# Two-block forward pass with recurrence, attention, spatial gating and feed-forward layers

A Trainium2 kernel in Tile, and a series of changes to it. Each change is traced through the code, then its result is given.

Weights stream in `PLAN` order through three `raw` slots. ScalarE rounds each chunk to an F32R high part `h`, VectorE subtracts to get the low part `l`, and TensorE forms each product from three matmuls. PSUM is two pools of four one-bank tiles: `acc` for statistics and long accumulations, `wk` for short-lived products. RMS statistics come from `squares`, `stat_mm` and `rpow`, are broadcast over half a bank by `bcast_mm`, and are applied to products afterwards by `mulR`. Much element-wise work is written as generators that `rounds` advances between weight chunks, and the framework's tracked dependencies supply every semaphore.

## The inputs

The reference program's inputs, by name, type and shape:

~~~text
x: float32 [1, 256, 1024]
norm_mix_g: float32 [1, 1024]
w_in: float32 [1, 1024, 7168]
b_merge: float32 [1, 2048]
rel_table: float32 [1, 16, 257]
w_attn_out: float32 [1, 1024, 1024]
conv_w: float32 [1, 4, 1024]
conv_b: float32 [1, 1024]
w_rg_r: float32 [1, 16, 64, 64]
b_rg_r: float32 [1, 1024]
w_rg_i: float32 [1, 16, 64, 64]
b_rg_i: float32 [1, 1024]
rg_lambda: float32 [1, 1024]
w_rnn_out: float32 [1, 1024, 1024]
w_o: float32 [1, 1024, 1024]
norm_ffn_g: float32 [1, 1024]
w_ffn_in: float32 [1, 1024, 5632]
w_ffn_out: float32 [1, 2816, 1024]
final_norm_g: float32 [1024]
ffn_norm_2: float32 [2, 2, 1024]
ffn_w_in_2: float32 [2, 2, 1024, 5632]
ffn_w_out_2: float32 [2, 2, 2816, 1024]
mix_norm_2: float32 [2, 1024]
a_w_in_2: float32 [1, 1024, 4096]
a_ln_g_2: float32 [1, 2048]
a_ln_b_2: float32 [1, 2048]
a_w_s_2: float32 [1, 8, 128, 128]
a_b_s_2: float32 [1, 8, 128]
a_w_out_2: float32 [1, 2048, 1024]
kv_norm_2: float32 [1024]
w_kv_2: float32 [1024, 512]
b_w_q_2: float32 [1, 1024, 1024]
b_w_o_2: float32 [1, 1024, 1024]
final_norm_2: float32 [1024]
~~~

## The kernel

This version passes the check below. Parts that the changes do not touch are left out, as marked.

~~~python
import numpy as np
import concourse.bacc as bacc
import concourse.bass as bass
import concourse.tile as tile
from concourse import mybir
from concourse.bass_utils import run_bass_kernel_spmd
from concourse.masks import make_identity
F32 = mybir.dt.float32
F32R = mybir.dt.float32r
BF16 = mybir.dt.bfloat16
AF = mybir.ActivationFunctionType
ALU = mybir.AluOpType
AX = mybir.AxisListType.X
PSUM = bass.MemoryType.PSUM
S = 256
D = 1024
FF = 2816
NJ = FF // 128
NEG = -1e30
NB = 8
LA = NB - 1
NRAW = 3
def ffn_plan(n):
    w, o = f"{n}_in", f"{n}_out"
    g = [[("K", w, kp, (0, NJ, 1, NJ + 1)) for kp in pair] for pair in ((0, 1), (2, 3))]
    for kind, i in ffn_order():
        if kind == "G":
            g.append([("A", w, i), ("A", w, NJ + i)])
        else:
            g.append([("R", o, 2 * i), ("R", o, 2 * i + 1)])
    return g
def ffn_order():
    seq, j, r = [("G", 2), ("G", 3), ("G", 4), ("R", 0)], 5, 1
    while j < NJ:
        for _ in range(2):
            if j < NJ:
                seq.append(("G", j))
                j += 1
        seq.append(("R", r))
        r += 1
    return seq + [("R", i) for i in range(r, NJ // 2)]
def kplan(w, cts):
    return [[("K", w, kp, cts) for kp in pair] for pair in ((0, 1), (2, 3))]
def aplan(w, cts):
    return [[("A", w, cts[i]), ("A", w, cts[i + 1])] for i in range(0, len(cts), 2)]
def rplan(w, n):
    return [[("R", w, i), ("R", w, i + 1)] for i in range(0, n, 2)]
# ... lines 48 to 72 left out
PLAN = make_plan()
PARAMS = [
# ... lines 75 to 78 left out
OFF = {}
NPAR = 0
# ... lines 81 to 83 left out
class Builder:
    def __init__(self, tc, dram, pools):
        self.tc, self.nc, self.dram = tc, tc.nc, dram
        self.cp, self.rawp, self.hlp, self.accp, self.wkp = pools
        self.ci = 0
        self.preps = 0
        self.loads = 0
        self.raw = {}
        self.hl = {}
        self.gens = []
        self.R = None
        self.rcol = None
    @property
    def gi(self):
        return self.ci // 2
    def take(self):
        h, l = self.hl.pop(self.ci)
        spec = PLAN[self.ci // 2][self.ci % 2]
        self.ci += 1
        return h, l, spec
    def sb(self, name, shape, dt=F32):
        return self.cp.tile(shape, dt, tag=name, name=name)
    def wk(self):
        return self.wkp.tile([128, 2, 256], F32, tag="wk", name="wk")
    def acc(self):
        return self.accp.tile([128, 2, 256], F32, tag="acc", name="acc")
    def load(self):
        g = self.loads
        if g >= len(PLAN):
            return
        self.loads += 1
        self.raw[g] = self.rawp.tile([128, 2048], F32, tag="raw", name="raw")
        self.nc.sync.dma_start(self.raw[g], self.dram["w"][g])
        if g == 4:
            self.nc.sync.dma_start(self.gw, self.dram["gates"])
    def prep(self, pieces=1):
        n = self.preps
        g, c = divmod(n, 2)
        if g >= len(PLAN):
            return
        self.preps += 1
        nc = self.nc
        raw = self.raw[g][:, c * 1024:(c + 1) * 1024]
        h = self.hlp.tile([128, 1024], F32R, tag="h", name="h")
        l = self.hlp.tile([128, 1024], F32R, tag="l", name="l")
        w = 1024 // pieces
        for i in range(pieces):
            s = slice(i * w, (i + 1) * w)
            nc.scalar.activation(h[:, s], raw[:, s], AF.Copy)
            nc.vector.tensor_tensor(l[:, s], raw[:, s], h[:, s].bitcast(F32), op=ALU.subtract)
        self.hl[n] = (h, l)
        if c == 1:
            del self.raw[g]
            if self.loads < g + 1 + NRAW:
                self.load()
    def spawn(self, gen):
        self.gens.append(gen)
    def start(self, gen):
        next(gen)
        self.gens.append(gen)
    def refill(self):
        ahead = LA if self.ci > 12 else 4
        for _ in range(2):
            if self.preps < self.ci + ahead:
                self.prep()
    def rounds(self, n=2):
        for _ in range(n):
            keep = []
            for g in self.gens:
                try:
                    next(g)
                    keep.append(g)
                except StopIteration:
                    pass
            self.gens = keep
    def drain(self):
        while self.gens:
            self.rounds(1)
    def group(self, kinds, emit, mid=None, end=None, late=False):
        g = self.gi
        assert tuple(c[0:2] for c in PLAN[g]) == kinds, (g, PLAN[g], kinds)
        for c, hook in ((0, mid), (1, end)):
            emit(c, *self.take())
            if hook:
                hook()
            self.rounds()
            if c or not late:
                self.refill()
    def mm(self, out, lhsT, rhs, start, stop):
        self.nc.tensor.matmul(out, lhsT, rhs, start=start, stop=stop, skip_group_check=True)
    def mm3(self, out, wh, wl, xh, xl, start, stop):
        self.mm(out, wh, xh, start, False)
        self.mm(out, wh, xl, False, False)
        self.mm(out, wl, xh, False, stop)
    def pe_k(self, h, l, kp, xs, outs):
        XH, XL = xs
        order = [(kk, o) for kk in range(2) for o in range(4)]
        if kp == 3:
            order = [(kk, o) for o in range(4) for kk in range(2)]
        for kk, o in order:
            k = 2 * kp + kk
            s = slice(kk * 512 + o * 128, kk * 512 + o * 128 + 128)
            self.mm3(outs[o], h[:, s], l[:, s], XH[:, k, :], XL[:, k, :],
                     start=(k == 0 and o % 2 == 0), stop=(k == 7))
    def pe_a(self, h, l, xs, out, first):
        XH, XL = xs
        for k in range(8):
            s = slice(k * 128, k * 128 + 128)
            self.mm3(out, h[:, s], l[:, s], XH[:, k, :], XL[:, k, :], start=(first and k == 0), stop=(k == 7))
    def pe_r(self, h, l, zh, zl, accs, first, last):
        for o in range(8):
            s = slice(o * 128, o * 128 + 128)
            self.mm3(accs[o // 2][:, o % 2, :], h[:, s], l[:, s], zh, zl,
                     start=(first and o % 2 == 0), stop=last)
    def pe_nat(self, h, l, kp, xs, banks):
        XH, XL = xs
        for kk in range(2):
            k = 2 * kp + kk
            s = slice(kk * 512, kk * 512 + 512)
            for t in range(2):
                ts = slice(t * 128, t * 128 + 128)
                out = banks[t].rearrange("p a b -> p (a b)")
                self.mm(out, XH[:, k, ts], h[:, s], k == 0, False)
                self.mm(out, XH[:, k, ts], l[:, s], False, False)
                self.mm(out, XL[:, k, ts], h[:, s], False, k == 7)
    def par(self, name, i, n=1):
        return self.P[:, OFF[name] + i:OFF[name] + i + n]
    def split_h(self, p, src, g, xs):
        for f in range(2):
            k = 2 * p + f
            self.nc.scalar.activation(xs[0][:, k, :], src[p][:, f, :], AF.Copy, scale=self.par(*g(k)))
    def split_l(self, p, src, g, xs):
        for f in range(2):
            k = 2 * p + f
            self.nc.vector.scalar_tensor_tensor(
                xs[1][:, k, :], src[p][:, f, :], self.par(*g(k)), xs[0][:, k, :].bitcast(F32),
                op0=ALU.mult, op1=ALU.subtract)
    def squares(self, src, dst):
        nc = self.nc
        for p in range(4):
            nc.scalar.activation(dst[p], src[p], AF.Square)
        for p in range(1, 4):
            nc.vector.tensor_tensor(dst[0], dst[0], dst[p], op=ALU.add)
    def stat_mm(self, acc, st, col, first):
        for t in range(2):
            for f in range(2):
                self.mm(st[:, 0, col + t:col + t + 1], acc[:, f, t * 128:(t + 1) * 128], self.ones[:, 0:1],
                        start=(first and t == 0 and f == 0), stop=(f == 1))
    def rpow(self, dst, src):
        self.nc.gpsimd.tensor_tensor(dst, src, self.mhalf[:, 0:src.shape[1]], op=ALU.pow)
    def bcast_mm(self, bank, half, col, start):
        for t in range(2):
            self.mm(bank[:, half, t * 128:(t + 1) * 128], col[:, t:t + 1].to_broadcast([128, 128]), self.ident,
                    start and t == 0, True)
    def stats_a(self, pool=None, kv=False):
        nc = self.nc
        self.st = (pool or self.acc)()
        self.R, self.rcol = (self.Rkv, self.rckv) if kv else (self.Rt, self.rc)
        self.stat_mm(self.sq[0], self.st, 0, True)
        nc.vector.tensor_scalar(self.v2, self.st[:, 0, 0:2], 1.0 / D, 1e-6, op0=ALU.mult, op1=ALU.add)
        self.rpow(self.rcol, self.v2)
    def stats_b(self):
        self.bcast_mm(self.st, 1, self.rcol, False)
        self.nc.scalar.activation(self.R, self.st[:, 1, :], AF.Copy)
    def Rpair(self):
        return self.R.unsqueeze(1).to_broadcast([128, 2, 256])
    def mulR(self, dst, bank):
        self.nc.vector.tensor_tensor(dst, bank, self.Rpair(), op=ALU.mult)
    def hl_split(self, src, zh, zl):
        self.nc.scalar.activation(zh, src, AF.Copy)
        self.nc.vector.tensor_tensor(zl, src, zh.bitcast(F32), op=ALU.subtract)
    def resid(self, p, bank, scale):
        if scale == 1.0:
            self.nc.vector.tensor_tensor(self.X[p], bank, self.X[p], op=ALU.add)
        else:
            self.nc.vector.scalar_tensor_tensor(self.X[p], bank, scale, self.X[p], op0=ALU.mult, op1=ALU.add)
    def setup(self):
        nc, dram = self.nc, self.dram
        self.P = self.sb("par", [128, NPAR])
        self.X = [self.sb(f"x{p}", [128, 2, 256]) for p in range(4)]
        self.XS = (self.sb("xh", [128, 8, 256], F32R), self.sb("xl", [128, 8, 256], F32R))
        self.RR = [self.sb(f"rr{i}", [128, 8, 256], F32R) for i in range(4)]
        self.SA = self.sb("sa", [128, 8 * 259])
        self.SL = {c: self.sb("s" + c, [128, 2048]) for c in "bcdfgh"}
        self.ident = self.sb("ident", [128, 128])
        self.ones = self.sb("ones", [128, 128])
        self.mhalf = self.sb("mhalf", [128, 2])
        self.Rt = self.sb("rt", [128, 256])
        self.R1 = self.sb("r1t", [128, 256])
        self.Rkv = self.sb("rkv", [128, 256])
        self.rckv = self.sb("rckv", [128, 2])
        self.v2 = self.sb("v2", [128, 2])
        self.rc = self.sb("rc", [128, 2])
        self.tiny = self.sb("tiny", [128, 1])
        self.c8 = self.sb("c8", [128, 8])
        self.nc8 = self.sb("nc8", [128, 8])
        self.half = self.sb("half", [128, 24])
        self.sq = self.view("b", 4)
        nc.scalar.dma_start(self.P, dram["par"])
        x_load = lambda p: nc.sync.dma_start(self.X[p], dram["x"][:, 2 * p:2 * p + 2, :])
        x_load(0)
        self.warm_up()
        for g in range(2):
            t = self.rawp.tile([128, 2048], F32, tag="raw", name="raw")
            for c in range(2):
                if 2 * g + c:
                    x_load(2 * g + c)
                n = 512 if 2 * g + c == 0 else 1024
                for o in range(c * 1024, (c + 1) * 1024, n):
                    nc.sync.dma_start(t[:, o:o + n], dram["w"][g, :, o:o + n])
            self.raw[g] = t
        self.loads = 2
        self.load()
        self.gw = self.SL["h"].rearrange("p (a b) -> p a b", b=128)
        make_identity(nc, self.ident)
        nc.gpsimd.memset(self.ones, 1.0)
        nc.gpsimd.memset(self.mhalf, -0.5)
        nc.gpsimd.memset(self.tiny, 2.0 ** -115)
    def warm_up(self):
        nc = self.nc
        nc.vector.memset(self.SL["c"][:, 0:64], 0.0)
        junk = self.SL["c"][:, 0:64].bitcast(BF16)
        bank = self.wk()
        for _ in range(48):
            self.mm(bank[:, 0, 0:128], junk, junk, True, True)
        nc.scalar.preload_act_table_set("exp_and_others")
    def view(self, c, n):
        t = self.SL[c]
        w = 2048 // n
        return [t[:, i * w:(i + 1) * w].rearrange("p (a b) -> p a b", b=256) for i in range(n)]
    def start_k(self, kinds, outs, mids=None):
        for gi in range(2):
            self.group(kinds, lambda c, h, l, s: self.pe_k(h, l, s[2], self.XS, outs))
    def block1(self):
        nc, dram = self.nc, self.dram
        SA, SL, RR = self.SA, self.SL, self.RR
        g = lambda k: ("norm_mix_g", k)
        for p in range(4):
            self.split_h(p, self.X, g, self.XS)
            self.split_l(p, self.X, g, self.XS)
            self.prep(2 if p == 0 else 1)
        self.squares(self.X, self.sq)
        xr = SA.rearrange("p (a b) -> p a b", b=259)
        nc.gpsimd.memset(xr[:, :, 0:3], 0.0)
        gw = self.gw
        xc = SL["b"].rearrange("p (a b) -> p a b", b=256)
        rt = SL["c"].rearrange("p (a b) -> p a b", b=256)
# ... lines 331 to 337 left out
        def xr_ev(bank, p):
            self.mulR(xr[:, 2 * p:2 * p + 2, 3:259], bank)
            yield
        def a_group(dst_ev, first=None, hold=False):
            bank = self.wk()
            self.group((w, w), lambda c, h, l, s: self.pe_a(h, l, self.XS, bank[:, c, :], c == 0), mid=first,
                       end=None if hold else lambda: self.spawn(dst_ev(bank)))
            return bank
        b.append(a_group(None, self.stats_a, hold=True))
        def first():
            self.stats_b()
            for p in range(3):
                self.spawn(xr_ev(b[p], p))
        a_group(lambda bk: xr_ev(bk, 3), first)
        self.spawn(self.lru(xr, xc, rt, it, gr, gb, ga, gw))
        def mul_ev(dst, p):
            def f(bank):
                self.mulR(dst[:, 2 * p:2 * p + 2, :], bank)
                yield
            return f
# ... lines 358 to 363 left out
        V = SL["c"].rearrange("p (t c) -> p t c", c=1024)
        for cg in range(2):
            banks = [self.wk(), self.wk()]
            def v_ev(banks=banks, cg=cg):
                for t in range(2):
                    nc.scalar.activation(V[:, t, cg * 512:(cg + 1) * 512], banks[t].rearrange("p a b -> p (a b)"),
                                         AF.Copy, scale=self.rcol[:, t:t + 1])
                    yield
# ... lines 372 to 376 left out
        PT = self.carve("b", 1024, 2, 384) + self.carve("d", 1536, 1, 384) + self.carve("f", 1536, 1, 384)
# ... lines 378 to 380 left out
        OH, OL = RR[2], RR[3]
# ... lines 382 to 400 left out
            def bias_add(h):
                nc.vector.scalar_tensor_tensor(ss[h], sps[h][:, 0:384], 0.125, bt[:, h, :], op0=ALU.mult, op1=ALU.add)
            def maxes(h):
                nc.vector.tensor_reduce(sm[h][:, 0:1], ss[h][:, 0:128], AX, ALU.max, negate=True)
                nc.vector.tensor_reduce(sm[h][:, 1:2], ss[h][:, 128:384], AX, ALU.max, negate=True)
            def exps(h):
                nc.scalar.activation(ss[h][:, 0:128], ss[h][:, 0:128], AF.Exp, bias=sm[h][:, 0:1],
                                     accum_out=sm[h][:, 2:3])
                nc.scalar.activation(ss[h][:, 128:384], ss[h][:, 128:384], AF.Exp, bias=sm[h][:, 1:2],
                                     accum_out=sm[h][:, 3:4])
            def norm(h):
                nc.vector.reciprocal(sm[h][:, 4:6], sm[h][:, 2:4])
                nc.vector.tensor_scalar(ss[h][:, 0:128], ss[h][:, 0:128], sm[h][:, 4:5], None, op0=ALU.mult)
                nc.scalar.activation(ss[h][:, 128:384], ss[h][:, 128:384], AF.Copy, scale=sm[h][:, 5:6])
# ... lines 415 to 447 left out
        def qk_group(j):
            pool = self.wk if j in (0, 6, 7) else self.acc
            bank = self.wk()
            self.group((w, w), lambda c, h, l, s: self.pe_a(h, l, self.XS, bank[:, c, :], c == 0),
                       end=lambda: self.start(att(j, bank, pool, pool)),
                       late=True)
# ... lines 454 to 459 left out
        def yb_ev():
            for p in range(4):
                sl = slice(2 * p, 2 * p + 2)
                nc.vector.scalar_tensor_tensor(gb[:, sl, :], gb[:, sl, :], 1.0, accs[p], op0=ALU.add, op1=ALU.mult)
                if p % 2:
                    yield
# ... lines 466 to 469 left out
        MH, ML = RR[0], RR[1]
# ... lines 471 to 473 left out
        def merge(p):
            sl = slice(2 * p, 2 * p + 2)
            nc.vector.scalar_tensor_tensor(ga[:, sl, :], ga[:, sl, :], 1.0, accs2[p], op0=ALU.add, op1=ALU.mult)
            nc.vector.tensor_tensor(ga[:, sl, :], ga[:, sl, :], gb[:, sl, :], op=ALU.add)
            nc.scalar.activation(MH[:, sl, :], ga[:, sl, :], AF.Copy)
        def merge_l(p):
            sl = slice(2 * p, 2 * p + 2)
            nc.vector.tensor_tensor(ML[:, sl, :], ga[:, sl, :], MH[:, sl, :].bitcast(F32), op=ALU.subtract)
# ... lines 482 to 484 left out
        for half in range(2):
            b = [self.wk(), self.wk()]
            outs = [b[0][:, 0, :], b[0][:, 1, :], b[1][:, 0, :], b[1][:, 1, :]]
            def fin(b=b, half=half):
                for i in range(2):
                    p = 2 * half + i
                    self.resid(p, b[i], 0.5)
                    self.split_h(p, self.X, gf, self.XS)
                for i in range(2):
                    self.split_l(2 * half + i, self.X, gf, self.XS)
# ... lines 495 to 499 left out
    def carve(self, c, off, n, w):
        return [self.SL[c][:, off + i * w:off + (i + 1) * w] for i in range(n)]
    def lru(self, xr, xc, rt, it, gr, gb, ga, gw):
        nc, P = self.nc, self.par
        SA, SL, RR = self.SA, self.SL, self.RR
        A2 = SA[:, 0:2048]
        def conv(k):
            nc.scalar.activation(xc[:, k, :], xr[:, k, 0:256], AF.Identity, bias=P("conv_b", k), scale=P("conv_w", k))
            for j in range(1, 4):
                nc.vector.scalar_tensor_tensor(xc[:, k, :], xr[:, k, j:j + 256], P("conv_w", 8 * j + k), xc[:, k, :],
                                               op0=ALU.mult, op1=ALU.add)
# ... lines 511 to 582 left out
        for k in range(8):
            nc.vector.tensor_tensor_scan(hh[:, k, :], aa[:, k, :], it[:, k, :], 0.0, op0=ALU.mult, op1=ALU.add)
            if k % 2:
                sl = slice(k - 1, k + 1)
                nc.scalar.activation(gr[:, sl, :], gr[:, sl, :], AF.Gelu_apprx_tanh)
                yield
        for p in range(4):
# ... lines 590 to 593 left out
            yield
        for gates, o in ((gb, 16), (ga, 8)):
            for k in range(8):
                nc.scalar.activation(gates[:, k, :], gates[:, k, :], AF.Tanh, bias=self.half[:, o + k:o + k + 1], scale=0.5)
                yield
                if o == 8:
                    yield
    def tail_group(self, name, ks, zf, accs, fin, fin_l):
        g = self.gi
        assert [c[:3] for c in PLAN[g]] == [("R", name, k) for k in ks], (PLAN[g], name, ks)
        hl = [self.take()[:2] for c in range(2)]
        self.rounds(1)
        for p in range(4):
            for o in (2 * p, 2 * p + 1):
                for i, k in enumerate(ks):
                    s = slice(o * 128, o * 128 + 128)
                    zh, zl = zf(k)
                    self.mm3(accs[p][:, o % 2, :], hl[i][0][:, s], hl[i][1][:, s], zh, zl, start=False, stop=(i == 1))
            fin(p)
            if p:
                fin_l(p - 1)
        fin_l(3)
        self.rounds(1)
        self.refill()
    def ffn(self, n, fin, fin_l, stats=None, nat=False):
        nc = self.nc
        a, r = ("A", f"{n}_in"), ("R", f"{n}_out")
        HH, HL = self.RR[0], self.RR[1]
        tmp = [self.SA[:, i * 512:(i + 1) * 512].rearrange("p (a b) -> p a b", b=256) for i in range(4)]
        def ev(j, bank):
            t = tmp[j % 4]
            self.mulR(t, bank)
            yield
            nc.scalar.activation(t[:, 0, :], t[:, 0, :], AF.Silu)
            yield
            nc.vector.tensor_tensor(t[:, 1, :], t[:, 0, :], t[:, 1, :], op=ALU.mult)
            yield
            self.hl_split(t[:, 1, :], HH[:, j % 8, :], HL[:, j % 8, :])
            yield
        b = [self.wk(), self.wk()]
        self.start_k((("K", f"{n}_in"),) * 2, [b[0][:, 0, :], b[0][:, 1, :], b[1][:, 0, :], b[1][:, 1, :]])
        sa, sbb = stats or (self.stats_a, self.stats_b)
        def first():
            sbb()
            for j in range(3):
                self.spawn(ev(j, b[j]))
        accs = None
        for kind, i in ffn_order():
            if kind == "G":
                bank = self.wk()
                if i == 2:
                    b.append(bank)
                self.group((a, a), lambda c, h, l, s: self.pe_a(h, l, self.XS, bank[:, c, :], c == 0),
                           mid={2: sa, 3: first}.get(i),
                           end=None if i == 2 else lambda: self.spawn(ev(i, bank)))
            elif i < NJ // 2 - 1:
                if accs is None:
                    accs = self.ffn_accs(nat)
                self.group((r, r), lambda c, h, l, s: (self.pe_rn if nat else self.pe_r)(
                    h, l, HH[:, s[2] % 8, :], HL[:, s[2] % 8, :], accs, not nat and s[2] == 0, False))
        zf = lambda k: (HH[:, k % 8, :], HL[:, k % 8, :])
        if nat:
            self.tail_nat(f"{n}_out", (NJ - 2, NJ - 1), zf, accs, fin)
        else:
            self.tail_group(f"{n}_out", (NJ - 2, NJ - 1), zf, accs, lambda p: fin(p, accs[p]), fin_l)
    def ffn_accs(self, nat):
        accs = [self.acc() for _ in range(4)]
        if nat:
            for b in range(4):
                t, cg = divmod(b, 2)
                for i in range(4):
                    k = 4 * cg + i
                    self.mm(accs[b][:, i // 2, (i % 2) * 128:(i % 2) * 128 + 128],
                            self.X[k // 2][:, k % 2, t * 128:(t + 1) * 128], self.ident2, i == 0, False)
        return accs
    def pe_rn(self, h, l, zh, zl, accs, first, last, banks=range(4)):
        for b in banks:
            t, cg = divmod(b, 2)
            out = accs[b].rearrange("p a b -> p (a b)")
            s, ts = slice(cg * 512, cg * 512 + 512), slice(t * 128, t * 128 + 128)
            self.mm(out, zh[:, ts], h[:, s], first, False)
            self.mm(out, zh[:, ts], l[:, s], False, False)
            self.mm(out, zl[:, ts], h[:, s], False, last)
    def tail_nat(self, name, ks, zf, accs, fin):
        g = self.gi
        assert [c[:3] for c in PLAN[g]] == [("R", name, k) for k in ks]
        hl = [self.take()[:2] for c in range(2)]
        self.rounds(1)
        for b in range(4):
            for i, k in enumerate(ks):
                self.pe_rn(hl[i][0], hl[i][1], *zf(k), accs, False, i == 1, (b,))
            fin(b, accs[b])
    def boundary(self, scale, g, xs=None):
        xs = xs or self.XS
        def fin(p, bank):
            self.resid(p, bank, scale)
            self.split_h(p, self.X, g, xs)
        def fin_l(p):
            self.split_l(p, self.X, g, xs)
        return fin, fin_l
    def block2(self):
        nc, dram, P = self.nc, self.dram, self.par
        SA, SL, RR = self.SA, self.SL, self.RR
        XG = self.view("c", 4)
        def fin(p, bank):
            self.resid(p, bank, 1.0)
            for f in range(2):
                k = 2 * p + f
                nc.vector.tensor_scalar(XG[p][:, f, :], self.X[p][:, f, :], P("final_norm_g", k), None, op0=ALU.mult)
            self.split_h(p, XG, lambda k: ("ffn_norm", k), self.XS)
        def fin_l(p):
            self.split_l(p, XG, lambda k: ("ffn_norm", k), self.XS)
        self.ffn("f0", fin, fin_l)
        sq2 = self.view("d", 4)
        self.squares(self.X, self.sq)
        self.squares(XG, sq2)
        r1c = self.sb("r1c", [128, 2])
        s2 = self.sb("s2", [128, 4])
        def sa():
            self.st = self.acc()
            self.R, self.rcol = self.Rt, self.rc
            self.stat_mm(self.sq[0], self.st, 0, True)
            self.stat_mm(sq2[0], self.st, 2, False)
            nc.vector.tensor_scalar(self.v2, self.st[:, 0, 0:2], 1.0 / D, 1e-6, op0=ALU.mult, op1=ALU.add)
            self.rpow(r1c, self.v2)
            nc.vector.tensor_tensor(s2[:, 2:4], self.st[:, 0, 2:4], r1c, op=ALU.mult)
            nc.vector.tensor_tensor(s2[:, 2:4], s2[:, 2:4], r1c, op=ALU.mult)
            nc.vector.tensor_scalar(s2[:, 2:4], s2[:, 2:4], 1.0 / D, 1e-6, op0=ALU.mult, op1=ALU.add)
            self.rpow(s2[:, 0:2], s2[:, 2:4])
            nc.vector.tensor_tensor(self.rc, s2[:, 0:2], r1c, op=ALU.mult)
        def sbb():
            self.stats_b()
            st1 = self.acc()
            self.bcast_mm(st1, 0, r1c, True)
            nc.scalar.activation(self.R1, st1[:, 0, :], AF.Copy)
            def mat():
                for p in range(4):
                    nc.vector.tensor_tensor(self.X[p], XG[p], self.R1.unsqueeze(1).to_broadcast([128, 2, 256]),
                                            op=ALU.mult)
                    yield
                    yield
            self.spawn(mat())
        fin, fin_l = self.boundary(0.5, lambda k: ("mix_norm", k))
        self.ffn("f1", fin, fin_l, stats=(sa, sbb))
        self.squares(self.X, self.sq)
        fin, fin_l = self.boundary(1.0, lambda k: ("ffn_norm", 8 + k))
        self.sgu(fin, fin_l)
        self.squares(self.X, self.sq)
        KX = (RR[2], RR[3])
        fin, fin_l = self.boundary(0.5, lambda k: ("ffn_norm", 16 + k))
        self.ffn("f2", fin, fin_l)
        self.squares(self.X, self.sq)
        def kv_split():
            for p in range(4):
                self.split_h(p, self.X, lambda k: ("kv_norm", k), KX)
                yield
                self.split_l(p, self.X, lambda k: ("kv_norm", k), KX)
                yield
        def sb3():
            self.stats_b()
            self.spawn(kv_split())
        fin, fin_l = self.boundary(0.5, lambda k: ("mix_norm", 8 + k))
        self.ffn("f3", fin, fin_l, stats=(lambda: self.stats_a(kv=True), sb3))
        self.squares(self.X, self.sq)
        Kt = SL["c"][:, 0:512].rearrange("p (a b) -> p a b", b=256)
        Vt = SL["c"][:, 512:1024].rearrange("p (t c) -> p t c", c=256)
        kb, vb = self.acc(), self.acc()
        def kv_emit(c, h, l, s):
            kp = s[2]
            XH, XL = KX
            for kk in range(2):
                k = 2 * kp + kk
                for o in range(2):
                    sl = slice(kk * 512 + o * 128, kk * 512 + o * 128 + 128)
                    self.mm3(kb[:, o, :], h[:, sl], l[:, sl], XH[:, k, :], XL[:, k, :], k == 0 and o == 0, k == 7)
                sl = slice(kk * 512 + 256, kk * 512 + 512)
                for t in range(2):
                    ts = slice(t * 128, t * 128 + 128)
                    self.mm(vb[:, t, :], XH[:, k, ts], h[:, sl], k == 0 and t == 0, False)
                    self.mm(vb[:, t, :], XH[:, k, ts], l[:, sl], False, False)
                    self.mm(vb[:, t, :], XL[:, k, ts], h[:, sl], False, k == 7)
        for gi in range(2):
            self.group((("K", "kv"),) * 2, kv_emit)
        def kv_ev(R=self.R, rcol=self.rcol):
            nc.vector.tensor_tensor(Kt, kb, R.unsqueeze(1).to_broadcast([128, 2, 256]), op=ALU.mult)
            for t in range(2):
                nc.scalar.activation(Vt[:, t, :], vb[:, t, :], AF.Copy, scale=rcol[:, t:t + 1])
            yield
        self.spawn(kv_ev())
        fin, fin_l = self.boundary(1.0, lambda k: ("ffn_norm", 24 + k))
        self.stick(Kt, Vt, fin, fin_l)
        self.squares(self.X, self.sq)
        self.gfin = SL["c"][:, 0:1024]
        nc.gpsimd.dma_start(self.gfin, dram["gfin"].partition_broadcast(128))
        self.ss = self.sb("ss", [128, 2, 2])
        self.ffn("f4", self.final_bank, None, nat=True)
        assert not self.gens
    def final_bank(self, b, bank):
        nc = self.nc
        t, cg = divmod(b, 2)
        flat = bank.rearrange("p a b -> p (a b)")
        part = lambda name, c: self.SL[name][:, (2 * t + c) * 512:(2 * t + c + 1) * 512]
        s0, s1, v, r = self.ss[:, t, 0:1], self.ss[:, t, 1:2], self.v2[:, t:t + 1], self.rc[:, t:t + 1]
        nc.scalar.activation(part("d", cg), flat, AF.Square, accum_out=s1 if cg else s0)
        nc.vector.scalar_tensor_tensor(part("f", cg), flat, 0.5, self.gfin[:, cg * 512:(cg + 1) * 512],
                                       op0=ALU.mult, op1=ALU.mult)
        if cg == 0:
            nc.vector.tensor_scalar(s0, s0, 0.25 / D, 1e-6, op0=ALU.mult, op1=ALU.add)
            return
        nc.vector.tensor_scalar(v, s1, 0.25 / D, s0, op0=ALU.mult, op1=ALU.add)
        self.rpow(r, v)
        nc.scalar.activation(part("f", 0), part("f", 0), AF.Copy, scale=r)
        nc.vector.tensor_scalar(part("f", 1), part("f", 1), r, None, op0=ALU.mult)
        for c in range(2):
            nc.sync.dma_start(self.dram["out"][t * 128:(t + 1) * 128, c * 512:(c + 1) * 512], part("f", c))
    def sgu(self, fin, fin_l):
        nc, dram, P = self.nc, self.dram, self.par
        SA, SL, RR = self.SA, self.SL, self.RR
        vg = [SL["c"], SL["d"]]
        u = [SL["f"].rearrange("p (a b) -> p a b", b=256), SL["g"].rearrange("p (a b) -> p a b", b=256)]
        e1 = SL["h"].rearrange("p (a b) -> p a b", b=128)
        ws = SA[:, 1024:2048].rearrange("p (g t) -> p g t", t=128)
        tmp = [SA[:, i * 512:(i + 1) * 512].rearrange("p (a b) -> p a b", b=256) for i in range(2)]
        rs = SL["b"][:, 0:1024]
        bs = SL["b"][:, 1024:2048]
        st6 = self.sb("bn6", [128, 2, 4, 6])
        mv = self.sb("mv", [128, 2, 2])
        rstd = self.sb("rstd", [128, 2])
        nc.gpsimd.dma_start(ws, dram["ws"])
        nc.gpsimd.affine_select(out=ws, in_=ws, pattern=[[0, 8], [1, 128]], compare_op=ALU.is_ge, fill=0.0,
                                base=0, channel_multiplier=-1)
        def row_sums():
            nc.gpsimd.dma_start(bs, dram["bs"].partition_broadcast(128))
            wsf = ws.rearrange("p g t -> p (g t)")
            bk = [self.wk().rearrange("p a b -> p (a b)") for _ in range(2)]
            for i in range(2):
                self.mm(bk[i], self.ones, wsf[:, i * 512:(i + 1) * 512], True, True)
            for i in range(2):
                nc.scalar.activation(rs[:, i * 512:(i + 1) * 512], bk[i], AF.Copy)
            yield
            for c in range(16):
                g = c // 2
                nc.vector.scalar_tensor_tensor(e1[:, c, :], rs[:, g * 128:(g + 1) * 128], P("ln_b", c),
                                               bs[:, g * 128:(g + 1) * 128], op0=ALU.mult, op1=ALU.add)
                if c % 2:
                    yield
        def v_ev(banks, cg):
            sl = slice(cg * 512, (cg + 1) * 512)
            for t in range(2):
                nc.scalar.activation(vg[t][:, sl], banks[t].rearrange("p a b -> p (a b)"), AF.Gelu_apprx_tanh,
# ... lines 844 to 863 left out
                def mid():
                    if cg == 0 and gi == 0:
                        return
                    if cg == 1 and gi == 0:
                        self.stats_b()
                        self.spawn(row_sums())
# ... lines 870 to 874 left out
        def u_ev(bank, p):
            d = u[p // 4][:, 2 * (p % 4):2 * (p % 4) + 2, :]
            self.mulR(d, bank)
            yield
            nc.scalar.activation(d, d, AF.Gelu_apprx_tanh)
            yield
        UH, UL = (RR[0], RR[1]), (RR[2], RR[3])
# ... lines 882 to 900 left out
        for p in range(8):
            bank = self.wk()
            def end():
                self.spawn(u_ev(bank, p))
                if p >= 2:
                    self.spawn(mix(p - 2))
# ... lines 907 to 909 left out
            def mid2():
                if r < 2:
                    self.spawn(mix(6 + r))
# ... lines 913 to 918 left out
    def stick(self, Kt, Vt, fin, fin_l):
        nc = self.nc
        SL, RR = self.SL, self.RR
# ... lines 922 to 927 left out
        OH, OL = RR[0], RR[1]
# ... lines 929 to 947 left out
        def softplus(T):
            i, z = T % 2, zs[T]
            for h in range(2):
                nc.vector.scalar_tensor_tensor(sp[i][:, h, :], z[h][:, 0:384], 0.0, t1[i][:, h, :], op0=ALU.max, op1=ALU.add)
            nc.vector.tensor_copy(sh[i][:, :, 128:512], sp[i])
            nc.vector.tensor_tensor(sl[i][:, :, 128:512], sp[i], sh[i][:, :, 128:512].bitcast(F32), op=ALU.subtract)
        def sums(T):
            i, z = T % 2, zs[T]
            for n, s in enumerate((sh[i], sl[i])):
                for h in range(2):
                    self.mm(z[h][:, 0:384], self.ntri, s[:, h, 128:512], False, False)
                for h in range(2):
                    self.mm(z[h][:, 0:256].rearrange("p (b t) -> p b t", t=128), self.nones, ends(s[:, h, :], 4),
                            False, n == 1)
            for h in range(2):
                nc.scalar.activation(ex[i][:, h, :], z[h][:, 0:384], AF.Exp)
        def values(T):
            kp, i = T // 4, T % 2
            ob = zs[T][0][:, 0:256]
            for kt in range(2):
                for h, r in enumerate(rows):
                    hc = slice((2 * kp + h) * 64, (2 * kp + h) * 64 + 64)
                    self.mm(ob[r, kt * 128:256], Vt[:, kt, hc], ex[i][:, h, kt * 256:kt * 128 + 256], kt == 0, kt == 1)
            nc.scalar.activation(OH[:, T, :], ob, AF.Copy)
        def values_l(T):
            ob = zs.pop(T)[0][:, 0:256]
            nc.vector.tensor_tensor(OL[:, T, :], ob, OH[:, T, :].bitcast(F32), op=ALU.subtract)
        def q_ev(bank, p):
            nc.vector.scalar_tensor_tensor(q[:, 2 * p:2 * p + 2, :], bank, 0.125, self.Rpair(), op0=ALU.mult, op1=ALU.mult)
            yield
# ... lines 978 to 996 left out
        def o_work(half, kp):
# ... lines 998 to 1001 left out
            for kk in range(2):
# ... lines 1003 to 1007 left out
                if kk and kp == 3:
                    for i in range(2):
                        fin(2 * half + i, wo[half][i])
                    for i in range(2):
                        fin_l(2 * half + i)
                if kk:
                    self.refill()
                yield
        def steps():
            for T in range(8):
                yield from q_work(T)
            for half, kp in O2_ORDER:
                yield from o_work(half, kp)
# ... lines 1021 to 1032 left out
                nc.scalar.preload_act_table_set("natural_log_exp_and_others")
            at(sums, slot - 4)
            at(values_l, slot - 5)
            at(softplus, slot - 3)
            if slot != 10:
                next(work, None)
            at(scores, slot - 2)
        assert next(work, None) is None
    def stick_consts(self):
        nc = self.nc
        self.ntri = self.sb("ntri", [128, 128], F32R)
        self.nones = self.sb("nones", [128, 128], F32R)
        self.ident2 = self.sb("ident2", [128, 128])
        t = [self.SL["g"][:, i * 128:(i + 1) * 128] for i in range(2)]
        nc.vector.tensor_scalar(self.ident2, self.ident, 2.0, None, op0=ALU.mult)
        self.identb = self.sb("identb", [128, 128], BF16)
        self.maskb = self.sb("maskb", [128, 128], BF16)
        nc.gpsimd.memset(t[0], -1.0)
        nc.vector.tensor_copy(self.nones, t[0])
        make_identity(nc, self.identb)
        nc.gpsimd.affine_select(out=t[1], in_=t[0], pattern=[[-1, 128]], compare_op=ALU.is_ge, fill=0.0,
                                base=0, channel_multiplier=1)
        nc.vector.tensor_copy(self.ntri, t[1])
        nc.gpsimd.memset(self.maskb, 0.0)
        nc.gpsimd.affine_select(out=self.maskb, in_=self.maskb, pattern=[[1, 128]], compare_op=ALU.is_gt, fill=NEG,
                                base=0, channel_multiplier=-1)
def build(tc, dram):
    with tc.manual_schedule(), \
            tc.tile_pool(name="const", bufs=1) as cp, \
            tc.tile_pool(name="raw", bufs=NRAW) as rawp, \
            tc.tile_pool(name="hl", bufs=NB) as hlp, \
            tc.tile_pool(name="accp", bufs=4, space=PSUM) as accp, \
            tc.tile_pool(name="wkp", bufs=4, space=PSUM) as wkp:
        b = Builder(tc, dram, (cp, rawp, hlp, accp, wkp))
        b.setup()
        b.stick_consts()
        b.block1()
        b.block2()
        assert b.gi == len(PLAN)
def stick_order():
    cols = []
    for T in range(8):
        kp, t = divmod(T, 4)
        for h in (2 * kp * 4 + t, (2 * kp + 1) * 4 + t):
            cols.extend(range(h * 64, h * 64 + 64))
    return np.array(cols)
def lay_weights(i):
    perm = stick_order()
# ... lines 1081 to 1102 left out
def lay_params(i):
    src = {
        "norm_mix_g": i["norm_mix_g"], "conv_w": i["conv_w"], "conv_b": i["conv_b"], "b_r": i["b_rg_r"],
        "b_i": i["b_rg_i"], "lam": i["rg_lambda"], "b_merge": i["b_merge"], "norm_ffn_g": i["norm_ffn_g"],
        "final_norm_g": i["final_norm_g"], "ffn_norm": i["ffn_norm_2"], "mix_norm": i["mix_norm_2"],
        "ln_g": i["a_ln_g_2"], "ln_b": i["a_ln_b_2"], "kv_norm": i["kv_norm_2"], "final_norm": i["final_norm_2"],
    }
    return np.ascontiguousarray(
        np.concatenate([np.asarray(src[n]).reshape(c, 128) for n, c in PARAMS], 0).T)
def lay_bias(table):
    t = np.arange(128)
    d0 = t[:, None] - t[None, :]
    d1 = d0 + 128
    idx = np.concatenate([d0, d1, d0], 1)
    idx = np.clip(idx, -128, 128) + 128
    b = np.asarray(table)[:, idx]
    return np.ascontiguousarray(b.reshape(8, 2, 128, 384).transpose(0, 2, 1, 3))
def lay_gates(wr, wi):
    out = np.zeros((128, 16, 128), np.asarray(wr).dtype)
    for n, w in enumerate((np.asarray(wr), np.asarray(wi))):
        for k in range(8):
            out[0:64, n * 8 + k, 0:64] = w[2 * k]
            out[64:128, n * 8 + k, 64:128] = w[2 * k + 1]
    return out
def lay_tokens(x):
    return np.ascontiguousarray(np.asarray(x).reshape(S, 8, 128).transpose(2, 1, 0))
def kernel(**inputs):
# ... lines 1130 to 1141 left out
    dram = {n: nc.dram_tensor(n, a.shape, mybir.dt.from_np(a.dtype), kind="ExternalInput").ap()
            for n, a in arrays.items()}
    dram["out"] = nc.dram_tensor("out", (S, D), F32, kind="ExternalOutput").ap()
# ... lines 1145 to 1149 left out
~~~

## The check

Each version is built for the chip and then run in the instruction-level simulator with its race detector on. The run must end, and the outputs must be finite and agree with the reference within bounds. A version can fail by a data race (a PSUM bank conflict among them), a semaphore race, a deadlock, NaN or inf, wrong values, a read of memory that it has not written, or a refusal by the build. The simulator fills memory that was never written with NaN and refuses most reads of bytes that still belong to an earlier tile. Tile gives a tile its slot at its first write; tiles of one tag take their slots in the order in which the code first writes them, while other ready work may be reordered; a deadlock over slots is found when the kernel is built.

## Change 1, to the kernel above

~~~diff
--- before.py
+++ after.py
@@ -281,7 +281,8 @@
         self.sq = self.view("b", 4)
         nc.scalar.dma_start(self.P, dram["par"])
         x_load = lambda p: nc.sync.dma_start(self.X[p], dram["x"][:, 2 * p:2 * p + 2, :])
-        x_load(0)
+        for f in range(2):
+            nc.sync.dma_start(self.X[0][:, f, :], dram["x"][:, f, :])
         self.warm_up()
         for g in range(2):
             t = self.rawp.tile([128, 2048], F32, tag="raw", name="raw")
@@ -311,9 +312,9 @@
         t = self.SL[c]
         w = 2048 // n
         return [t[:, i * w:(i + 1) * w].rearrange("p (a b) -> p a b", b=256) for i in range(n)]
-    def start_k(self, kinds, outs, mids=None):
+    def start_k(self, kinds, outs, ends=(None, None)):
         for gi in range(2):
-            self.group(kinds, lambda c, h, l, s: self.pe_k(h, l, s[2], self.XS, outs))
+            self.group(kinds, lambda c, h, l, s: self.pe_k(h, l, s[2], self.XS, outs), end=ends[gi])
     def block1(self):
         nc, dram = self.nc, self.dram
         SA, SL, RR = self.SA, self.SL, self.RR
@@ -615,7 +616,7 @@
         fin_l(3)
         self.rounds(1)
         self.refill()
-    def ffn(self, n, fin, fin_l, stats=None, nat=False):
+    def ffn(self, n, fin, fin_l, stats=None, nat=False, mids=(None, None)):
         nc = self.nc
         a, r = ("A", f"{n}_in"), ("R", f"{n}_out")
         HH, HL = self.RR[0], self.RR[1]
@@ -626,12 +627,15 @@
             yield
             nc.scalar.activation(t[:, 0, :], t[:, 0, :], AF.Silu)
             yield
-            nc.vector.tensor_tensor(t[:, 1, :], t[:, 0, :], t[:, 1, :], op=ALU.mult)
+            if nat:
+                nc.vector.scalar_tensor_tensor(t[:, 1, :], t[:, 0, :], 0.5, t[:, 1, :], op0=ALU.mult, op1=ALU.mult)
+            else:
+                nc.vector.tensor_tensor(t[:, 1, :], t[:, 0, :], t[:, 1, :], op=ALU.mult)
             yield
             self.hl_split(t[:, 1, :], HH[:, j % 8, :], HL[:, j % 8, :])
             yield
         b = [self.wk(), self.wk()]
-        self.start_k((("K", f"{n}_in"),) * 2, [b[0][:, 0, :], b[0][:, 1, :], b[1][:, 0, :], b[1][:, 1, :]])
+        self.start_k((("K", f"{n}_in"),) * 2, [b[0][:, 0, :], b[0][:, 1, :], b[1][:, 0, :], b[1][:, 1, :]], mids)
         sa, sbb = stats or (self.stats_a, self.stats_b)
         def first():
             sbb()
@@ -664,7 +668,7 @@
                 for i in range(4):
                     k = 4 * cg + i
                     self.mm(accs[b][:, i // 2, (i % 2) * 128:(i % 2) * 128 + 128],
-                            self.X[k // 2][:, k % 2, t * 128:(t + 1) * 128], self.ident2, i == 0, False)
+                            self.X[k // 2][:, k % 2, t * 128:(t + 1) * 128], self.ident, i == 0, False)
         return accs
     def pe_rn(self, h, l, zh, zl, accs, first, last, banks=range(4)):
         for b in banks:
@@ -706,16 +710,16 @@
         self.ffn("f0", fin, fin_l)
         sq2 = self.view("d", 4)
         self.squares(self.X, self.sq)
-        self.squares(XG, sq2)
         r1c = self.sb("r1c", [128, 2])
         s2 = self.sb("s2", [128, 4])
-        def sa():
+        def early():
             self.st = self.acc()
             self.R, self.rcol = self.Rt, self.rc
             self.stat_mm(self.sq[0], self.st, 0, True)
-            self.stat_mm(sq2[0], self.st, 2, False)
             nc.vector.tensor_scalar(self.v2, self.st[:, 0, 0:2], 1.0 / D, 1e-6, op0=ALU.mult, op1=ALU.add)
             self.rpow(r1c, self.v2)
+        def sa():
+            self.stat_mm(sq2[0], self.st, 2, False)
             nc.vector.tensor_tensor(s2[:, 2:4], self.st[:, 0, 2:4], r1c, op=ALU.mult)
             nc.vector.tensor_tensor(s2[:, 2:4], s2[:, 2:4], r1c, op=ALU.mult)
             nc.vector.tensor_scalar(s2[:, 2:4], s2[:, 2:4], 1.0 / D, 1e-6, op0=ALU.mult, op1=ALU.add)
@@ -734,7 +738,7 @@
                     yield
             self.spawn(mat())
         fin, fin_l = self.boundary(0.5, lambda k: ("mix_norm", k))
-        self.ffn("f1", fin, fin_l, stats=(sa, sbb))
+        self.ffn("f1", fin, fin_l, stats=(sa, sbb), mids=(lambda: self.squares(XG, sq2), early))
         self.squares(self.X, self.sq)
         fin, fin_l = self.boundary(1.0, lambda k: ("ffn_norm", 8 + k))
         self.sgu(fin, fin_l)
@@ -792,20 +796,22 @@
         nc = self.nc
         t, cg = divmod(b, 2)
         flat = bank.rearrange("p a b -> p (a b)")
-        part = lambda name, c: self.SL[name][:, (2 * t + c) * 512:(2 * t + c + 1) * 512]
+        part = lambda name, t, c: self.SL[name][:, (2 * t + c) * 512:(2 * t + c + 1) * 512]
         s0, s1, v, r = self.ss[:, t, 0:1], self.ss[:, t, 1:2], self.v2[:, t:t + 1], self.rc[:, t:t + 1]
-        nc.scalar.activation(part("d", cg), flat, AF.Square, accum_out=s1 if cg else s0)
-        nc.vector.scalar_tensor_tensor(part("f", cg), flat, 0.5, self.gfin[:, cg * 512:(cg + 1) * 512],
-                                       op0=ALU.mult, op1=ALU.mult)
+        nc.scalar.activation(part("d", t, cg), flat, AF.Square, accum_out=s1 if cg else s0)
+        nc.vector.tensor_tensor(part("f", t, cg), flat, self.gfin[:, cg * 512:(cg + 1) * 512], op=ALU.mult)
         if cg == 0:
-            nc.vector.tensor_scalar(s0, s0, 0.25 / D, 1e-6, op0=ALU.mult, op1=ALU.add)
-            return
-        nc.vector.tensor_scalar(v, s1, 0.25 / D, s0, op0=ALU.mult, op1=ALU.add)
-        self.rpow(r, v)
-        nc.scalar.activation(part("f", 0), part("f", 0), AF.Copy, scale=r)
-        nc.vector.tensor_scalar(part("f", 1), part("f", 1), r, None, op0=ALU.mult)
-        for c in range(2):
-            nc.sync.dma_start(self.dram["out"][t * 128:(t + 1) * 128, c * 512:(c + 1) * 512], part("f", c))
+            nc.vector.tensor_scalar(s0, s0, 1.0 / D, 1e-6, op0=ALU.mult, op1=ALU.add)
+        else:
+            nc.vector.tensor_scalar(v, s1, 1.0 / D, s0, op0=ALU.mult, op1=ALU.add)
+            self.rpow(r, v)
+        if b >= 2:
+            t = b - 2
+            r = self.rc[:, t:t + 1]
+            nc.scalar.activation(part("f", t, 0), part("f", t, 0), AF.Copy, scale=r)
+            nc.vector.tensor_scalar(part("f", t, 1), part("f", t, 1), r, None, op0=ALU.mult)
+            for c in (1, 0):
+                nc.sync.dma_start(self.dram["out"][t * 128:(t + 1) * 128, c * 512:(c + 1) * 512], part("f", t, c))
     def sgu(self, fin, fin_l):
         nc, dram, P = self.nc, self.dram, self.par
         SA, SL, RR = self.SA, self.SL, self.RR
@@ -1042,9 +1048,7 @@
         nc = self.nc
         self.ntri = self.sb("ntri", [128, 128], F32R)
         self.nones = self.sb("nones", [128, 128], F32R)
-        self.ident2 = self.sb("ident2", [128, 128])
         t = [self.SL["g"][:, i * 128:(i + 1) * 128] for i in range(2)]
-        nc.vector.tensor_scalar(self.ident2, self.ident, 2.0, None, op0=ALU.mult)
         self.identb = self.sb("identb", [128, 128], BF16)
         self.maskb = self.sb("maskb", [128, 128], BF16)
         nc.gpsimd.memset(t[0], -1.0)
~~~

The change splits the first x load, moves XG's squares and the first statistic into hooks inside f1's opening groups, shifts f4's 0.5 factor into `ev`, drops `ident2`, and delays output scaling in `final_bank`. Two things are to be checked: whether `early` and `sa` together leave correct sums in `self.st`, and whether f4's banks carry X and the product at the ratio `final_bank`'s constants assume.

`group` calls `end` after chunk 1, so `squares(XG, sq2)` follows f1's first K group and `early` its second; `sa` is the `mid` of G 2, later still. `early` takes a fresh `acc` bank, and only its first matmul (t = 0, f = 0) has start set. The Trainium skill's page "PSUM — Partial Sum Buffer" states that this clears the has_written bits of the whole bank. Columns 0 and 1 are each overwritten, then added to. `sa` passes `first` False, and no start in this bank intervenes, so columns 2 and 3 do the same. Each holds its own sum, and `r1c` is written before `sa` reads it.

`ffn_accs` multiplies X by `self.ident`, so the banks open at X. Under `nat`, `ev` stores 0.5·silu·gate, so they end at X + 0.5·product, half of the former 2X + product. `final_bank` drops its 0.5 and turns `0.25 / D` into `1.0 / D`, which matches. Scaling runs at b = 2 and 3 with t = b - 2: `rc[:, 0]` is ready from b = 1, and `rc[:, 1]` is written earlier in the b = 3 call.

Verdict: it passes the check.

Result: the version passed the check.

## Change 2, on top of change 1

~~~diff
--- before.py
+++ after.py
@@ -224,11 +224,10 @@
             nc.scalar.activation(dst[p], src[p], AF.Square)
         for p in range(1, 4):
             nc.vector.tensor_tensor(dst[0], dst[0], dst[p], op=ALU.add)
+        nc.vector.tensor_tensor(dst[0][:, 0, :], dst[0][:, 0, :], dst[0][:, 1, :], op=ALU.add)
     def stat_mm(self, acc, st, col, first):
         for t in range(2):
-            for f in range(2):
-                self.mm(st[:, 0, col + t:col + t + 1], acc[:, f, t * 128:(t + 1) * 128], self.ones[:, 0:1],
-                        start=(first and t == 0 and f == 0), stop=(f == 1))
+            self.mm(st[:, 0, col + t:col + t + 1], acc[:, 0, t * 128:(t + 1) * 128], self.ones[:, 0:1], first and t == 0, True)
     def rpow(self, dst, src):
         self.nc.gpsimd.tensor_tensor(dst, src, self.mhalf[:, 0:src.shape[1]], op=ALU.pow)
     def bcast_mm(self, bank, half, col, start):
@@ -312,9 +311,9 @@
         t = self.SL[c]
         w = 2048 // n
         return [t[:, i * w:(i + 1) * w].rearrange("p (a b) -> p a b", b=256) for i in range(n)]
-    def start_k(self, kinds, outs, ends=(None, None)):
+    def start_k(self, kinds, outs, mids=None):
         for gi in range(2):
-            self.group(kinds, lambda c, h, l, s: self.pe_k(h, l, s[2], self.XS, outs), end=ends[gi])
+            self.group(kinds, lambda c, h, l, s: self.pe_k(h, l, s[2], self.XS, outs))
     def block1(self):
         nc, dram = self.nc, self.dram
         SA, SL, RR = self.SA, self.SL, self.RR
@@ -616,7 +615,7 @@
         fin_l(3)
         self.rounds(1)
         self.refill()
-    def ffn(self, n, fin, fin_l, stats=None, nat=False, mids=(None, None)):
+    def ffn(self, n, fin, fin_l, stats=None, nat=False):
         nc = self.nc
         a, r = ("A", f"{n}_in"), ("R", f"{n}_out")
         HH, HL = self.RR[0], self.RR[1]
@@ -635,7 +634,7 @@
             self.hl_split(t[:, 1, :], HH[:, j % 8, :], HL[:, j % 8, :])
             yield
         b = [self.wk(), self.wk()]
-        self.start_k((("K", f"{n}_in"),) * 2, [b[0][:, 0, :], b[0][:, 1, :], b[1][:, 0, :], b[1][:, 1, :]], mids)
+        self.start_k((("K", f"{n}_in"),) * 2, [b[0][:, 0, :], b[0][:, 1, :], b[1][:, 0, :], b[1][:, 1, :]])
         sa, sbb = stats or (self.stats_a, self.stats_b)
         def first():
             sbb()
@@ -667,8 +666,8 @@
                 t, cg = divmod(b, 2)
                 for i in range(4):
                     k = 4 * cg + i
-                    self.mm(accs[b][:, i // 2, (i % 2) * 128:(i % 2) * 128 + 128],
-                            self.X[k // 2][:, k % 2, t * 128:(t + 1) * 128], self.ident, i == 0, False)
+                    self.nc.tensor.transpose(accs[b][:, i // 2, (i % 2) * 128:(i % 2) * 128 + 128],
+                                             self.X[k // 2][:, k % 2, t * 128:(t + 1) * 128], self.ident)
         return accs
     def pe_rn(self, h, l, zh, zl, accs, first, last, banks=range(4)):
         for b in banks:
@@ -710,16 +709,16 @@
         self.ffn("f0", fin, fin_l)
         sq2 = self.view("d", 4)
         self.squares(self.X, self.sq)
+        self.squares(XG, sq2)
         r1c = self.sb("r1c", [128, 2])
         s2 = self.sb("s2", [128, 4])
-        def early():
+        def sa():
             self.st = self.acc()
             self.R, self.rcol = self.Rt, self.rc
             self.stat_mm(self.sq[0], self.st, 0, True)
+            self.stat_mm(sq2[0], self.st, 2, False)
             nc.vector.tensor_scalar(self.v2, self.st[:, 0, 0:2], 1.0 / D, 1e-6, op0=ALU.mult, op1=ALU.add)
             self.rpow(r1c, self.v2)
-        def sa():
-            self.stat_mm(sq2[0], self.st, 2, False)
             nc.vector.tensor_tensor(s2[:, 2:4], self.st[:, 0, 2:4], r1c, op=ALU.mult)
             nc.vector.tensor_tensor(s2[:, 2:4], s2[:, 2:4], r1c, op=ALU.mult)
             nc.vector.tensor_scalar(s2[:, 2:4], s2[:, 2:4], 1.0 / D, 1e-6, op0=ALU.mult, op1=ALU.add)
@@ -738,7 +737,7 @@
                     yield
             self.spawn(mat())
         fin, fin_l = self.boundary(0.5, lambda k: ("mix_norm", k))
-        self.ffn("f1", fin, fin_l, stats=(sa, sbb), mids=(lambda: self.squares(XG, sq2), early))
+        self.ffn("f1", fin, fin_l, stats=(sa, sbb))
         self.squares(self.X, self.sq)
         fin, fin_l = self.boundary(1.0, lambda k: ("ffn_norm", 8 + k))
         self.sgu(fin, fin_l)
~~~

The change folds the two halves in `squares`, gives `stat_mm` one matmul per t, returns f1's statistics to `sa`, and loads X into f4's banks with `nc.tensor.transpose`. Two things are to be checked: whether half 0 of each `squares` result holds the whole sum when `stat_mm` reads it, and whether `pe_rn`'s matmuls add to X in all 512 columns of each bank in `accs`.

`squares` adds p = 1 to 3 into `dst[0]`, then half 1 into half 0, so half 0 holds all eight slices. Both `squares` calls precede `self.ffn("f1", ...)`, and the matmuls in `sa` depend on that last add. Only t = 0 of the `first` call has start set; columns 1, 2 and 3 find clear bits and overwrite. The statistics hold.

Each bank of `accs` receives four transposes, i = 0 to 3, of 128 columns each. `transpose` is given no start flag. The Trainium skill's page "PSUM — Partial Sum Buffer" describes transposes packed into one bank as each carrying first_mm, which clears the whole bank's has_written bits and leaves the data. After i = 3 only columns 384–511 have the bit set.

`pe_rn` is called with `first` False, and its first matmul covers all 512 columns. It adds in 384–511 and overwrites X in 0–383. Over the two banks of a token row, 768 of 1024 features lose the residual. `final_bank` then squares those banks, so the remaining 256 features are scaled by a wrong mean square too. The output is wrong throughout.

Verdict: it gives wrong values.

Result: the version gave wrong values.

~~~text
output 0 (1, 256, 1024): relative error 9.909e-01 (under 2e-2 is asked for); farthest at (0, 12, 117): -1.0887342691421509 for -41.71471405029297
~~~

## Change 3, on top of change 1

~~~diff
--- before.py
+++ after.py
@@ -224,11 +224,10 @@
             nc.scalar.activation(dst[p], src[p], AF.Square)
         for p in range(1, 4):
             nc.vector.tensor_tensor(dst[0], dst[0], dst[p], op=ALU.add)
+        nc.vector.tensor_tensor(dst[0][:, 0, :], dst[0][:, 0, :], dst[0][:, 1, :], op=ALU.add)
     def stat_mm(self, acc, st, col, first):
         for t in range(2):
-            for f in range(2):
-                self.mm(st[:, 0, col + t:col + t + 1], acc[:, f, t * 128:(t + 1) * 128], self.ones[:, 0:1],
-                        start=(first and t == 0 and f == 0), stop=(f == 1))
+            self.mm(st[:, 0, col + t:col + t + 1], acc[:, 0, t * 128:(t + 1) * 128], self.ones[:, 0:1], first and t == 0, True)
     def rpow(self, dst, src):
         self.nc.gpsimd.tensor_tensor(dst, src, self.mhalf[:, 0:src.shape[1]], op=ALU.pow)
     def bcast_mm(self, bank, half, col, start):
@@ -281,8 +280,7 @@
         self.sq = self.view("b", 4)
         nc.scalar.dma_start(self.P, dram["par"])
         x_load = lambda p: nc.sync.dma_start(self.X[p], dram["x"][:, 2 * p:2 * p + 2, :])
-        for f in range(2):
-            nc.sync.dma_start(self.X[0][:, f, :], dram["x"][:, f, :])
+        x_load(0)
         self.warm_up()
         for g in range(2):
             t = self.rawp.tile([128, 2048], F32, tag="raw", name="raw")
~~~

The change adds the two halves together in `squares`, reduces `stat_mm` to one matmul per t over half 0, and loads `X[0]` with one DMA again. Two things are to be checked: whether `dst[0][:, 0, :]` holds the sum over all eight slices when `stat_mm` reads it, and whether the start flags leave each column of `st` holding only its own sum.

`squares` first adds `dst[1]` to `dst[3]` into `dst[0]`, which leaves the sum over p in each half f. The new line adds half 1 into half 0 in place; the two operands are disjoint and the output coincides exactly with the first. Since k = 2p + f, half 0 then holds all eight slices. `stat_mm` reads only `acc[:, 0, ...]`, and its matmul depends on that last VectorE write. The contraction with `ones` adds 128 partitions, so 8 × 128 = 1024 = D terms meet the factor `1.0 / D`.

In `early`, `stat_mm(self.sq[0], self.st, 0, True)` sets start only at t = 0. That output spans 128 partitions, so the bank's bits clear in all four quadrants and column 0 is written. Column 1 has a clear bit and is overwritten. `sa` writes columns 2 and 3 with `first` False; their bits are still clear, so they overwrite as well. With one matmul per column, nothing needs to add. `bcast_mm` later writes half 1, columns 256–511, also with clear bits. `x_load(0)` covers both slices of `X[0]`.

Verdict: it passes the check.

Result: the version passed the check.

## Change 4, on top of change 3

~~~diff
--- before.py
+++ after.py
@@ -280,7 +280,8 @@
         self.sq = self.view("b", 4)
         nc.scalar.dma_start(self.P, dram["par"])
         x_load = lambda p: nc.sync.dma_start(self.X[p], dram["x"][:, 2 * p:2 * p + 2, :])
-        x_load(0)
+        for f in range(2):
+            nc.sync.dma_start(self.X[0][:, f, :], dram["x"][:, f, :])
         self.warm_up()
         for g in range(2):
             t = self.rawp.tile([128, 2048], F32, tag="raw", name="raw")
@@ -736,7 +737,7 @@
                     yield
             self.spawn(mat())
         fin, fin_l = self.boundary(0.5, lambda k: ("mix_norm", k))
-        self.ffn("f1", fin, fin_l, stats=(sa, sbb), mids=(lambda: self.squares(XG, sq2), early))
+        self.ffn("f1", fin, fin_l, stats=(sa, sbb))
         self.squares(self.X, self.sq)
         fin, fin_l = self.boundary(1.0, lambda k: ("ffn_norm", 8 + k))
         self.sgu(fin, fin_l)
~~~

The change loads `X[0]` in two DMAs and calls `ffn` for f1 without the `mids` argument. Two things are to be checked: whether `sq2[0]` holds the summed squares of `XG` when `sa` passes it to `stat_mm`, and whether `self.st` and `r1c` hold this norm's bank and statistic when `sa` uses them.

Without the argument, `mids` is `(None, None)`, so neither `squares(XG, sq2)` nor `early` is emitted. `sq2[0]` therefore does not hold XG's squares, and `r1c` is never written.

`self.st` was last assigned in f0's `stats_a`. f1's `sa` and `stats_b` thus use f0's bank, which keeps its slot until f1's `nc.scalar.activation(self.R, self.st[:, 1, :], AF.Copy)`. `accp` has four slots. In f0, `pe_r` for k = 0 first writes `accs[0]`, `accs[1]` and `accs[2]` at o = 0, 2 and 4: 1 + 3 = 4. The matmul at o = 6 into `accs[3]` needs a fifth.

The three `accs` stay open until f0's tail, so only `st` could give way. Its last reader overwrites `Rt`, so it waits for every `mulR` of f0, j = 12 included. That one writes `tmp[0]`, which j = 8's `hl_split` must have read; the split writes `HH[:, 0, :]`, which waits for all of `pe_r` at k = 0, the blocked o = 6 included. The circle is closed. It is found while slots are assigned, before the unwritten `r1c` could be read.

Verdict: it deadlocks.

Result: the version deadlocked.

~~~text
DeadlockException: Deadlock detected!
Tile acc_3435 (needed by I-3454, InstMatmult from kernel.py::173) is waiting for a slot of tag 'acc' (without tag= or offset=, a tile's tag is its name) of pool 'accp' (bufs=4); all of that tag's slots are held by acc_3250, acc_3432, acc_3433, acc_3434.
Tile h_3493 (needed by I-3495, InstActivation from kernel.py::132) is waiting for a slot of tag 'h' (without tag= or offset=, a tile's tag is its name) of pool 'hl' (bufs=8); all of that tag's slots are held by h_3221, h_3255, h_3285, h_3323, h_3364, h_3396, h_3428, h_3463.
Tile raw_3526 (needed by I-3527, InstDMACopy from kernel.py::116) is waiting for a slot of tag 'raw' (without tag= or offset=, a tile's tag is its name) of pool 'raw' (bufs=3); all of that tag's slots are held by raw_3327, raw_3400, raw_3467.
[cut]
~~~

## Change 5, on top of change 3

~~~diff
--- before.py
+++ after.py
@@ -280,7 +280,8 @@
         self.sq = self.view("b", 4)
         nc.scalar.dma_start(self.P, dram["par"])
         x_load = lambda p: nc.sync.dma_start(self.X[p], dram["x"][:, 2 * p:2 * p + 2, :])
-        x_load(0)
+        for f in range(2):
+            nc.sync.dma_start(self.X[0][:, f, :], dram["x"][:, f, :])
         self.warm_up()
         for g in range(2):
             t = self.rawp.tile([128, 2048], F32, tag="raw", name="raw")
@@ -310,9 +311,9 @@
         t = self.SL[c]
         w = 2048 // n
         return [t[:, i * w:(i + 1) * w].rearrange("p (a b) -> p a b", b=256) for i in range(n)]
-    def start_k(self, kinds, outs, ends=(None, None)):
+    def start_k(self, kinds, outs, mids=None):
         for gi in range(2):
-            self.group(kinds, lambda c, h, l, s: self.pe_k(h, l, s[2], self.XS, outs), end=ends[gi])
+            self.group(kinds, lambda c, h, l, s: self.pe_k(h, l, s[2], self.XS, outs))
     def block1(self):
         nc, dram = self.nc, self.dram
         SA, SL, RR = self.SA, self.SL, self.RR
@@ -614,7 +615,7 @@
         fin_l(3)
         self.rounds(1)
         self.refill()
-    def ffn(self, n, fin, fin_l, stats=None, nat=False, mids=(None, None)):
+    def ffn(self, n, fin, fin_l, stats=None, nat=False):
         nc = self.nc
         a, r = ("A", f"{n}_in"), ("R", f"{n}_out")
         HH, HL = self.RR[0], self.RR[1]
@@ -633,7 +634,7 @@
             self.hl_split(t[:, 1, :], HH[:, j % 8, :], HL[:, j % 8, :])
             yield
         b = [self.wk(), self.wk()]
-        self.start_k((("K", f"{n}_in"),) * 2, [b[0][:, 0, :], b[0][:, 1, :], b[1][:, 0, :], b[1][:, 1, :]], mids)
+        self.start_k((("K", f"{n}_in"),) * 2, [b[0][:, 0, :], b[0][:, 1, :], b[1][:, 0, :], b[1][:, 1, :]])
         sa, sbb = stats or (self.stats_a, self.stats_b)
         def first():
             sbb()
@@ -708,16 +709,16 @@
         self.ffn("f0", fin, fin_l)
         sq2 = self.view("d", 4)
         self.squares(self.X, self.sq)
+        self.squares(XG, sq2)
         r1c = self.sb("r1c", [128, 2])
         s2 = self.sb("s2", [128, 4])
-        def early():
+        def sa():
             self.st = self.acc()
             self.R, self.rcol = self.Rt, self.rc
             self.stat_mm(self.sq[0], self.st, 0, True)
+            self.stat_mm(sq2[0], self.st, 2, False)
             nc.vector.tensor_scalar(self.v2, self.st[:, 0, 0:2], 1.0 / D, 1e-6, op0=ALU.mult, op1=ALU.add)
             self.rpow(r1c, self.v2)
-        def sa():
-            self.stat_mm(sq2[0], self.st, 2, False)
             nc.vector.tensor_tensor(s2[:, 2:4], self.st[:, 0, 2:4], r1c, op=ALU.mult)
             nc.vector.tensor_tensor(s2[:, 2:4], s2[:, 2:4], r1c, op=ALU.mult)
             nc.vector.tensor_scalar(s2[:, 2:4], s2[:, 2:4], 1.0 / D, 1e-6, op0=ALU.mult, op1=ALU.add)
@@ -736,7 +737,7 @@
                     yield
             self.spawn(mat())
         fin, fin_l = self.boundary(0.5, lambda k: ("mix_norm", k))
-        self.ffn("f1", fin, fin_l, stats=(sa, sbb), mids=(lambda: self.squares(XG, sq2), early))
+        self.ffn("f1", fin, fin_l, stats=(sa, sbb))
         self.squares(self.X, self.sq)
         fin, fin_l = self.boundary(1.0, lambda k: ("ffn_norm", 8 + k))
         self.sgu(fin, fin_l)
~~~

The change loads `X[0]` in two DMAs, removes the hooks from `start_k` and `ffn`, and puts XG's squares ahead of f1 and both statistics inside `sa`. Two things are to be checked: whether `sq2[0]` is fully summed and folded before `sa` reads it, and whether the second `stat_mm` leaves columns 0 to 3 of `self.st` each holding its own sum.

`squares(XG, sq2)` now stands right after `squares(self.X, self.sq)` and before `self.ffn("f1", ...)`. XG was written for every p by the `fin` calls in f0's tail. ScalarE squares the four parts, VectorE makes three adds and the fold, and `sa` follows as the `mid` of G 2, after both K groups. Its matmul reads `sq2[0][:, 0, :]`, whose last writer is the fold, so the tracked dependency holds it. `mat`, which overwrites X from XG, is spawned only in `sbb`.

`sa` opens with `self.st = self.acc()`, its own bank; f0's statistic bank had its last read in f0's `stats_b`, so it no longer needs a slot. The t = 0 matmul of the first `stat_mm` carries start and clears the bank's bits. Column 1, then columns 2 and 3 with `first` False, each find a clear bit and take a single overwrite. No start falls between the two calls, so columns 0 to 3 keep separate sums. `rpow(r1c, self.v2)` precedes the three uses of `r1c` in `sa` and the one in `sbb`, and `start_k` no longer expects a hook from anyone.

Verdict: it passes the check.

Result: the version passed the check.

## Change 6, on top of change 3

~~~diff
--- before.py
+++ after.py
@@ -280,7 +280,8 @@
         self.sq = self.view("b", 4)
         nc.scalar.dma_start(self.P, dram["par"])
         x_load = lambda p: nc.sync.dma_start(self.X[p], dram["x"][:, 2 * p:2 * p + 2, :])
-        x_load(0)
+        for f in range(2):
+            nc.sync.dma_start(self.X[0][:, f, :], dram["x"][:, f, :])
         self.warm_up()
         for g in range(2):
             t = self.rawp.tile([128, 2048], F32, tag="raw", name="raw")
@@ -625,10 +626,7 @@
             yield
             nc.scalar.activation(t[:, 0, :], t[:, 0, :], AF.Silu)
             yield
-            if nat:
-                nc.vector.scalar_tensor_tensor(t[:, 1, :], t[:, 0, :], 0.5, t[:, 1, :], op0=ALU.mult, op1=ALU.mult)
-            else:
-                nc.vector.tensor_tensor(t[:, 1, :], t[:, 0, :], t[:, 1, :], op=ALU.mult)
+            nc.vector.tensor_tensor(t[:, 1, :], t[:, 0, :], t[:, 1, :], op=ALU.mult)
             yield
             self.hl_split(t[:, 1, :], HH[:, j % 8, :], HL[:, j % 8, :])
             yield
~~~

The change loads `X[0]` in two DMAs and makes `ev` multiply by plain `tensor_tensor` in every `ffn`, including the one with `nat` set. Two things are to be checked: whether both halves of `X[0]` have landed before `split_h` reads them, and whether f4's product enters `accs` at the scale relative to X that the residual and `final_bank` require.

The two new DMAs fill `X[0][:, 0, :]` and `X[0][:, 1, :]` from slices 0 and 1 of `dram["x"]`. `split_h` and `split_l` for p = 0 read exactly these halves, as k = 0 and k = 1. Each read carries a tracked dependency on the DMA that writes its half, so it waits for that completion, whatever the order on the queue. The load holds.

In f4, `ffn_accs` multiplies X by `self.ident`, so each bank opens at 1·X. `ev` now stores silu·gate with no factor, and `pe_rn` adds the product of that with the output weights at full weight. The bank ends at X + product. The kernel's required sum is 0.5·(2X + product) = X + 0.5·product: it seeded with `ident2`, twice the identity, and halved in `final_bank`.

`final_bank` in the version it starts from has no 0.5 left: it squares the bank, uses `1.0 / D`, and multiplies by `gfin`. Normalising by the root mean square removes only a factor common to both terms, and here X keeps weight 1 while the product is doubled. Every output row mixes the two in the wrong ratio.

Verdict: it gives wrong values.

Result: the version gave wrong values.

~~~text
output 0 (1, 256, 1024): relative error 1.320e-01 (under 2e-2 is asked for); farthest at (0, 0, 88): 16.601585388183594 for 9.34373664855957
~~~
